# A change to a kernel

A Trainium2 kernel in raw Bass. Each change is traced through the code before it is run; then its result is given, and at the end why.

## The inputs

From the reference program:

~~~python
D_MODEL = 1024
BATCH = 1
SEQ = 512
DEPTH = 1
HEAD_DIM = 64
ROPE_THETA = 10000.0
NORM_EPS = 1e-6
NEG = -1e30
NSA_HEADS = 12
NSA_KV_GROUPS = 3
NSA_HPG = NSA_HEADS // NSA_KV_GROUPS
CMP_BLOCK = 32
CMP_STRIDE = 16
CMP_HIDDEN = 256
SLC_BLOCK = 64
SLC_TOPK = 16
WIN_SIZE = 512
SLC_Q_BLOCK = 64
WIN_Q_BLOCK = 128
DIL_PAIRS = ((128, 1), (512, 4), (2048, 16))
DIL_GROUPS = len(DIL_PAIRS)
DIL_HPG = 4
DIL_HEADS = DIL_GROUPS * DIL_HPG
DIL_NKEYS = max(w // d + 1 for w, d in DIL_PAIRS)
DIL_Q_BLOCK = 128
D_FF = 4 * D_MODEL
Q_A_COLS = NSA_HEADS * HEAD_DIM
KV_A_COLS = NSA_KV_GROUPS * HEAD_DIM
GATE_A_COLS = 3 * NSA_HEADS
QKV_B_COLS = DIL_HEADS * HEAD_DIM
IN_SIZES = (Q_A_COLS, KV_A_COLS, KV_A_COLS, KV_A_COLS, KV_A_COLS, KV_A_COLS, KV_A_COLS,
            GATE_A_COLS, QKV_B_COLS, QKV_B_COLS, QKV_B_COLS, D_MODEL, D_MODEL)
IN_COLS = sum(IN_SIZES)
SPLIT_POINTS = tuple(int(c) for c in np.cumsum(IN_SIZES)[:-1])
DEPTH_2 = 2
DIFF_HEADS = 4
SB_HEADS = 8
def setup_inputs(seed=0):
    out = dict(first_inputs(seed))
    for name, value in second_inputs(seed + 1).items():
        if name != "x":
            out[name + "_2"] = value
    return out
def setup_inputs(seed=0):
    import zlib
    import numpy as np
    out = dict(_drawn_inputs(seed))
    spreads = {}
    factors = {'norm1_g': 8.0,
     'q_norm_a': 8.0,
     'k_norm_cmp': 8.0,
     'k_norm_slc': 8.0,
     'k_norm_win': 8.0,
     'cmp_k_pos': 4.713,
     'q_norm_b': 8.0,
     'k_norm_b': 8.0,
     'norm2_g': 2.931,
     'norm_attn_2': 4.731,
     'b_gate_2': 8.0,
     'diff_lambda_2': 5.814,
     'diff_subln_2': 29.142,
     'norm_ffn_2': 4.293,
     'norm_final_2': 7.961}
    for name, (base, spread) in spreads.items():
        noise = np.random.default_rng([zlib.crc32(name.encode()), seed]).standard_normal(out[name].shape)
        drawn = base * np.exp(spread * noise) if base else spread * noise
        out[name] = __import__('jax').numpy.asarray(drawn.astype(out[name].dtype))
    for name, factor in factors.items():
        out[name] = (out[name] * factor).astype(out[name].dtype)
    return out
~~~

## The kernel

This version passes the check below. Parts that the changes do not touch are left out, as marked.

~~~python
from contextlib import ExitStack
import concourse.bass as bass
from concourse import mybir
F32 = mybir.dt.float32
F32R = mybir.dt.float32r
BF16 = mybir.dt.bfloat16
ALU = mybir.AluOpType
ACT = mybir.ActivationFunctionType
AX_X = mybir.AxisListType.X
P = 128
S = 512
D = 1024
QT = S // P
KT = D // P
HD = 64
HALF = HD // 2
# ... lines 17 to 23 stand in the diff
CMP_N, CMP_PAD, CMP_STRIDE, CMP_LEN = 31, 32, 16, 32
CMP_HID = 256
DIL_GROUPS, DIL_HPG = 3, 4
BLK = 4
RAW_RING, SPLIT_RING = 2, 3
# ... lines 29 to 31 left out
N_MASK = 7
# ... lines 33 to 35 left out
M_ALL = N_MASK * P + QT * CMP_PAD
class Block:
    def __init__(self, pieces, split=True):
        self.pieces, self.split = pieces, split
        self.kts = max(p[5] + p[2] for p in pieces)
        self.width = max(p[6] + p[4] for p in pieces)
class Panel:
    def __init__(self, blocks, width, kts=None, rope=None, turn=False, twice=False, query=False, dest=None, tile0=0,
                 col=0, src=None, up=False, group=0, tiles=0, split_at=None):
        self.blocks, self.width, self.kts = blocks, width, kts
        self.rope, self.turn, self.twice, self.query = rope, turn, twice, query
        self.dest, self.tile0, self.col, self.src = dest, tile0, col, src
# ... lines 48 to 52 left out
        at, ps = 0, []
# ... lines 54 to 58 left out
    return Panel(blocks, at, kts=kts, **what)
def make_plan():
    w = "w_in"
    qa, kc, ks, vs, kw, vw, gn = 0, 768, 1152, 1344, 1536, 1728, 1920
# ... lines 63 to 66 left out
            panel([(w, qa, 512)], rope=G_QA, dest="qa", tile0=0, query=True),
            panel([(w, qa + 512, 256)], rope=G_QA, dest="qa", tile0=4, query=True),
            panel([(w, ks, 192)], rope=G_KS, dest="ks", tile0=0, twice=True),
            panel([(w, kw, 192)], rope=G_KW, dest="kw", tile0=0, twice=True),
# ... lines 71 to 115 left out
    for kind, panels, how in first + layer:
# ... lines 117 to 130 left out
def attention_units(who):
    units, sets = [], 0
    for i in range(QT):
# ... lines 134 to 146 stand in the diff
                for g in range(DIL_GROUPS):
                    for hh in range(2):
                        j0 = max(0, i - 1) if g == 0 else 0
                        off, own = ((BAND, CAUSAL), (MOD4, MOD4C), (MOD16, MOD16C))[g]
                        units.append(dict(i=i, h=g * DIL_HPG + h0 + hh, br=g, set=sets, slot=g * 2 + hh, size=6, vd=HD,
                                          head0=h0, width=(i + 1 - j0) * P, j0=j0, nj=i + 1 - j0,
                                          masks=[((j - j0) * P, own if j == i else off) for j in range(j0, i + 1)]))
                sets += 1
        if who == "diff":
            for h0 in range(0, 4, 2):
                for hh in range(2):
                    for c in range(2):
                        units.append(dict(i=i, h=(h0 + hh) * 2 + c, br=c, set=sets, slot=hh * 2 + c, size=4, vd=P,
                                          head0=h0, width=w, j0=0, nj=i + 1, masks=diag))
                sets += 1
        if who == "stick":
            for h in range(8):
# ... lines 164 to 169 stand in the diff
    stages = first + layer
    blocks, n_split, n_direct = [], 0, 0
    layer_block0 = None
    for n, (kind, panels, how) in enumerate(stages):
# ... lines 174 to 184 left out
        last = n == len(first) - 1 or n == len(stages) - 1 or stages[n + 1][0] == "compress"
# ... lines 186 to 188 left out
    def adds(stage):
        kind, panels, how = stage
# ... lines 191 to 205 left out
        if kind == "attend":
            units, sets = attention_units(how["who"])
            n = len(units)
            a.update(scores=n, probs=n, probs_turned=n, pT_act=n // 2, pT_dve=n // 2, outs=n, combined=sets)
            if how["who"] == "stick":
# ... lines 211 to 216 stand in the diff
                a.update(lam_dots=1, lam_exps=1)
        if kind == "subln":
            a.update(squares=1, mean=1, root=1, roped=1)
# ... lines 220 to 230 left out
        a.update(split_blocks=spl)
# ... lines 232 to 235 left out
    for n, st in enumerate(stages):
# ... lines 237 to 241 left out
    def value(st, name, n, loop):
        v = st[2]["base"].get(name, 0) + n
        return v if loop is None else v + loop * per_layer[name]
    with ExitStack() as ctx:
        def sb(name, shape, dt=F32, scope=ctx):
            return scope.enter_context(nc.sbuf_tensor(name, shape, dt))
# ... lines 248 to 255 left out
        masks = sb("masks", [P, M_ALL], BF16)
        ident_b = sb("ident_b", [P, P], BF16)
        gains = sb("gains", [P, 6, HD])
        gcos, gsin = sb("gcos", [P, QT, HD]), sb("gsin", [P, QT, HD])
        small = sb("small", [P, 192])
# ... lines 261 to 263 left out
        pos_col = sb("pos_col", [P, 2, 16])
# ... lines 265 to 273 stand in the diff
            stage_s, stage_t = sb("stage_s", [P, QT, BANK], F32, r), sb("stage_t", [P, QT, BANK], F32, r)
            stage_u = sb("stage_u", [P, QT, BANK], F32, r)
        with ExitStack() as r:
# ... lines 277 to 287 stand in the diff
            stick_after = sb("stick_after", [P, 2, BANK], F32, r)
        sb("mid_space", [P, 2 * KT * S])
        dest = {}
        with ExitStack() as r:
# ... lines 292 to 298 stand in the diff
                                       sb("hid_h", [P, 2, 192], F32, r2))
                cmp_b = sb("cmp_b", [P, 2, 2], F32, r2)
                kc_n, kc_t = sb("kc_n", [P, HD], F32, r2), sb("kc_t", [P, HD], F32, r2)
                kc_u = sb("kc_u", [P, 2 * HD], F32, r2)
            with ExitStack() as r2:
                y_nsa = sb("y_nsa", [P, QT, 768], F32, r2)
        with ExitStack() as r:
            dest["qb"], dest["kb"] = sb("q_dil", [P, 6, S], F32, r), sb("k_dil", [P, 6, S], F32, r)
            v_dil = sb("v_dil", [P, QT, 768], F32, r)
# ... lines 308 to 320 stand in the diff
        with ExitStack() as r:
            gate_T = sb("gate_T", [P, 16, S], F32, r)
            part_a, part_b = sb("part_a", [P, 2, S], F32, r), sb("part_b", [P, 2, S], F32, r)
# ... lines 324 to 328 left out
        ps = [ctx.enter_context(nc.psum_tensor(f"bank{b}", [P, BANK], F32)) for b in range(8)]
# ... lines 330 to 334 left out
        setup = sem("setup")
# ... lines 336 to 342 stand in the diff
        stored = sem("stored")
        block = ctx.enter_context(nc.Block())
        def staging(st):
            return dict(nsa=(stage_s, stage_t, stage_u), dil=stage_dil, diff=(stage_s, stage_t, stage_u),
# ... lines 347 to 363 left out
        class Splitter:
            def __init__(self, eng, which):
                self.eng, self.which, self.next = eng, which, 0
            def upto(self, st, n, loop):
                while self.next < min(n, st[2]["spl_ahead"]):
# ... lines 369 to 371 left out
                    if self.which == "hi":
                        self.eng.wait_ge(landed[b.raw % RAW_RING], landing(b, loop))
                        if b.spl >= SPLIT_RING:
                            self.eng.wait_ge(products, of_blocks(b.spl - SPLIT_RING + 1, 4, loop))
                        nc.scalar.activation(w_hi[:, slot, 0:n_el], raw[:, b.raw % RAW_RING, 0:n_el],
                                             ACT.Copy).then_inc(w_hi_ready, 1)
                    else:
                        self.eng.wait_ge(w_hi_ready, of_blocks(b.spl + 1, 1, loop))
# ... lines 380 to 396 left out
        def bufs(who):
            return dict(nsa=nsa_bufs, dil=dil_bufs, diff=two_bufs, stick=two_bufs)[who]
# ... lines 399 to 411 stand in the diff
            def loads(bs, loop):
# ... lines 413 to 429 left out
        def _(act):
            spl = Splitter(act, "hi")
            def norm(st, loop):
                for i in range(QT):
                    if i:
                        act.wait_ge(sm["squares"], value(st, "squares", i, loop))
                    nc.scalar.activation(square_junk[:, :], x_sb[:, i, :], ACT.Square,
                                         accum_out=small[:, i:i + 1]).then_inc(sm["squares"], 1)
# ... lines 438 to 444 left out
            def proj(st, loop):
# ... lines 446 to 462 left out
                for k, p in enumerate(panels):
# ... lines 464 to 470 left out
                    for i in range(QT):
# ... lines 472 to 479 left out
                        elif p.twice and not roped:
# ... lines 481 to 483 left out
                            ins = nc.scalar.activation(pair[:, :, 1, :], heads, ACT.Copy)
                        else:
                            to = stage_s if roped else stage_u
                            scale = HD ** -0.5 if p.query and not (roped and p.rope >= 0) else 1.0
                            ins = nc.scalar.activation(to[:, i, 0:p.width], b[:, 0:p.width], ACT.Copy, scale=scale)
                        ins.then_inc(sm["staged"], 1)
# ... lines 490 to 503 left out
            def compress(st, loop):
                for kv in range(2):
# ... lines 506 to 517 stand in the diff
                probs, pT, parts = bufs(who)
# ... lines 519 to 525 stand in the diff
                        src = ps[s % 4][:, 0:W]
                        if s >= 4:
                            act.wait_ge(sm["probs_turned"], value(st, "probs_turned", s - 3, loop))
                        if who == "stick":
                            if s >= 2:
                                act.wait_ge(sm["stick_scan"], value(st, "stick_scan", s - 1, loop))
                            act.wait_ge(sm["scores"], value(st, "scores", s + 1, loop))
# ... lines 533 to 551 stand in the diff
                act.wait_ge(sm["mean"], value(st, "mean", 1, loop))
                nc.scalar.activation(small[:, 16:32], small[:, 16:32], ACT.Sqrt).then_inc(sm["root"], 1)
            def gates(st, loop):
                for k, p in enumerate(st[1]):
                    spl.upto(st, last_block(p) + SPLIT_RING, loop)
                    for q in range(4):
                        act.wait_ge(products, bank_count(p, q, loop))
                        t = 4 * k + q
                        nc.scalar.activation(gate_T[:, t, :], ps[bank_set(k) + q][:, :], ACT.Sigmoid,
                                             bias=bgate[:, t:t + 1] if st[2]["bias"] else 0.0
                                             ).then_inc(sm["gated"], 1)
            def mix(st, loop):
                for k, p in enumerate(st[1]):
                    spl.upto(st, last_block(p) + SPLIT_RING, loop)
                    for q in range(2):
                        t = 2 * k + q
                        act.wait_ge(sm["mixed"], value(st, "mixed", t + 1, loop))
                        nc.scalar.activation(h_hi[:, t, :], part_a[:, t % 2, :],
                                             ACT.Copy).then_inc(sm["split_hi"], 1)
            def add(st, loop):
# ... lines 572 to 627 left out
        def _(pool):
# ... lines 629 to 717 left out
            pool.dma_start(g_final[:, :], A["norm_final_2"].unsqueeze(0).to_broadcast([P, D])).then_inc(consts_in, 16)
        @block.vector
        def _(dve):
# ... lines 721 to 728 left out
            def norm(st, loop):
                dve.wait_ge(sm["squares"], value(st, "squares", QT, loop))
                nc.vector.tensor_scalar(small[:, 4:8], small[:, 0:4], 1.0 / D, EPS, ALU.mult,
                                        ALU.add).then_inc(sm["mean"], 1)
                dve.wait_ge(sm["root"], value(st, "root", 1, loop))
                nc.vector.reciprocal(small[:, 0:4], small[:, 4:8])
                dve.drain()
# ... lines 736 to 738 left out
            def proj(st, loop):
                stage_s, stage_t, stage_u = staging(st)
# ... lines 741 to 746 stand in the diff
                    if p.rope is None:
# ... lines 748 to 755 left out
                    if p.rope != now:
# ... lines 757 to 770 left out
                        dve.drain()
# ... lines 772 to 805 left out
            def compress(st, loop):
# ... lines 807 to 827 left out
                dve.drain()
                nc.vector.tensor_tensor(kc_t[n, :], kc_n[n, :], kc_n[n, :], ALU.mult)
                dve.drain()
                nc.vector.tensor_reduce(small[n, 0:1], kc_t[n, :], AX_X, ALU.add)
                dve.drain()
                nc.vector.tensor_scalar(small[n, 1:2], small[n, 0:1], 1.0 / HD, EPS, ALU.mult,
                                        ALU.add).then_inc(sm["mean"], 1)
                dve.wait_ge(sm["root"], value(st, "root", 1, loop))
                nc.vector.reciprocal(small[n, 2:3], small[n, 1:2])
                dve.drain()
                nc.vector.scalar_tensor_tensor(kc_n[n, :], kc_n[n, :], small[n, 2:3], gains[n, G_KC, :], ALU.mult,
                                               ALU.mult)
                dve.drain()
# ... lines 841 to 843 left out
                dve.drain()
                nc.vector.tensor_tensor(kc_n[n, :], kc_n[n, :], tables[n, C_COSC:C_COSC + HD], ALU.mult)
                dve.drain()
                nc.vector.tensor_tensor(kc_u[n, 0:HD], kc_n[n, :], kc_t[n, :], ALU.add)
                nc.vector.tensor_tensor(kc_u[n, HD:P], kc_n[n, :], kc_t[n, :], ALU.add).then_inc(sm["roped"], 1)
                shut = g_nsa[:, 0, :].rearrange("p (h b) -> p h b", b=3)[:, :, 0]
                nc.vector.tensor_scalar(shut, shut, tables[:, C_VALID:C_VALID + 1], None, ALU.mult)
# ... lines 851 to 858 stand in the diff
                    dve.drain()
                    nc.vector.tensor_tensor(small[:, 0:6].rearrange("p (g h) -> p g h", g=3),
                                            small[:, 8:10].unsqueeze(1).to_broadcast([P, 3, 2]),
# ... lines 862 to 878 stand in the diff
                    dve.drain()
                    nc.vector.tensor_reduce(small[:, 30:32], small[:, 24:30].rearrange("p (g h) -> p h g", g=3), AX_X,
                                            ALU.add)
# ... lines 882 to 888 stand in the diff
                    nc.vector.reciprocal(w[:, 0:4], den[:, 0:4])
                    dve.drain()
                    odd = w[:, 1:4:2]
                    nc.vector.tensor_scalar(odd, odd, sub_col[:, 2:3], None, ALU.mult)
                dve.drain()
                cols = n * u["vd"]
                nc.vector.tensor_tensor(parts[:, 0:cols].rearrange("p (n d) -> p n d", n=n),
                                        bank[:, 0:cols].rearrange("p (n d) -> p n d", n=n),
                                        w[:, 0:n].unsqueeze(2).to_broadcast([P, n, u["vd"]]),
                                        ALU.mult).then_inc(sm["combined"], 1)
                dve.drain()
                if who == "diff":
                    pr = parts[:, 0:512].rearrange("p (h c d) -> p h c d", h=2, c=2)
# ... lines 902 to 908 stand in the diff
            def attend(st, loop):
# ... lines 910 to 918 stand in the diff
                    nc.vector.tensor_tensor(prod, lam[:, :, 0, :], lam[:, :, 1, :], ALU.mult)
                    dve.drain()
                    nc.vector.tensor_reduce(small[:, 0:2], prod, AX_X, ALU.add).then_inc(sm["lam_dots"], 1)
                    dve.wait_ge(sm["lam_exps"], value(st, "lam_exps", 1, loop))
                    nc.vector.tensor_tensor(sub_col[:, 3:4], small[:, 3:4], small[:, 2:3], ALU.subtract)
                    dve.drain()
# ... lines 925 to 931 stand in the diff
                        if who == "stick":
                            dve.wait_ge(sm["probs"], value(st, "probs", s + 1, loop))
                            if s >= 2:
                                dve.wait_ge(sm["stick_weights"], value(st, "stick_weights", s - 1, loop))
# ... lines 936 to 952 stand in the diff
                y = y_two[:, :, :].rearrange("p i n -> p (i n)")
                nc.vector.tensor_tensor(sq, y, y, ALU.mult)
                dve.drain()
                nc.vector.tensor_reduce(small[:, 0:16], sq.rearrange("p (n d) -> p n d", d=P), AX_X,
                                        ALU.add).then_inc(sm["squares"], 1)
                dve.drain()
                nc.vector.tensor_scalar(small[:, 16:32], small[:, 0:16], 1.0 / P, EPS, ALU.mult,
                                        ALU.add).then_inc(sm["mean"], 1)
                dve.wait_ge(sm["root"], value(st, "root", 1, loop))
                nc.vector.reciprocal(small[:, 32:48], small[:, 16:32])
                dve.drain()
# ... lines 964 to 1052 left out
        def _(pe):
# ... lines 1054 to 1099 left out
                            pe.wait_ge(sm["turned"], value(st, "turned", tiles - 3, loop))
# ... lines 1101 to 1125 left out
            def compress(st, loop):
                b0 = st[1][0].blocks
                for kv in range(2):
                    if kv:
                        pe.wait_ge(sm["hidden"], value(st, "hidden", 1, loop))
                    for half in range(2):
# ... lines 1132 to 1134 left out
                        for ht in range(2):
                            for k in range(8):
# ... lines 1137 to 1140 left out
                                ins = nc.tensor.matmul(ps[2 + ht][:, 0:1], w[:, k, ht * P:(ht + 1) * P],
                                                       pos_col[:, kv, kt:kt + 1], start=kt == 0, stop=kt == 15)
                        ins.then_inc(direct_used, 1)
                    ins = nc.tensor.matmul(ps[7][0:2, 0:2], ident[:, 0:2], ident[:, 0:2], start=True, stop=True)
                    ins.then_inc(sm["hidden_ps"], 1)
                pe.wait_ge(sm["hidden"], value(st, "hidden", 1, loop))
                for ht in range(2):
                    ins = nc.tensor.matmul(ps[4][0:96, 0:HD], hid_h[:, 0, ht * 96:ht * 96 + 96], w2_sb[:, 0, ht, :],
# ... lines 1149 to 1159 stand in the diff
                                    ident[0:96, 0:96]).then_inc(sm["turned_ps"], 1)
            def operands(who, u):
                i, h, br = u["i"], u["h"], u["br"]
                r = slice(HD * (h % 2), HD * (h % 2) + HD)
                n, kn = slice(i * P, (i + 1) * P), slice(u["j0"] * P, (i + 1) * P)
# ... lines 1165 to 1174 stand in the diff
                            lambda j: v_dil[:, j, h * HD:(h + 1) * HD])
                c = (h // 2) * P if who == "diff" else h * HD
                return dest["dq"][r, h // 2, n], dest["dk"][r, h // 2, kn], lambda j: v_two[:, j, c:c + u["vd"]]
            def attend(st, loop):
# ... lines 1179 to 1198 stand in the diff
                            pe.wait_ge(sm["stick_weights"], value(st, "stick_weights", t + 1, loop))
                        else:
                            pe.wait_ge(sm["probs"], value(st, "probs", t + 1, loop))
                        if t >= 2:
                            if t % 2:
                                pe.wait_ge(sm["pT_dve"], value(st, "pT_dve", t // 2, loop))
# ... lines 1205 to 1231 stand in the diff
                    if k >= 2:
                        pe.wait_ge(sm["gated"], value(st, "gated", 4 * (k - 1), loop))
                    gemm(st, p, bank_set(k), h_hi, h_lo, False, loop)
            def mix(st, loop):
                for k, p in enumerate(st[1]):
                    cut, k_at, base = p.split_at, 0, bank_set(k)
                    if k >= 2:
                        pe.wait_ge(sm["parts"], value(st, "parts", 2 * (k - 1), loop))
                    for b in p.blocks:
                        pe.wait_ge(w_lo_ready, of_blocks(b.spl + 1, 1, loop))
                        slot = b.spl % SPLIT_RING
                        hi, lo = view(w_hi, slot, b), view(w_lo, slot, b)
                        parts = [(0, 0, cut), (2, cut, KT)]
                        parts = [(o, max(a, k_at), min(e, k_at + b.kts), a, e) for o, a, e in parts]
                        parts = [x for x in parts if x[1] < x[2]]
                        for o, ka, kb, a, e in parts:
                            for q in range(2):
                                n = slice(q * P, (q + 1) * P)
                                for kt in range(ka, kb):
# ... lines 1251 to 1253 left out
                                    for m, (l, r) in enumerate(ops):
                                        ins = nc.tensor.matmul(ps[base + o + q][:, :], l, r,
# ... lines 1256 to 1322 left out
    masks = np.concatenate([np.where(m, 0.0, NEG) for m in seen], 1).astype(np.float32)
# ... lines 1324 to 1326 left out
    return dict(tables=tables, masks=masks, lam_inits=lam)
# ... lines 1328 to 1342 left out
~~~

## The check

Each version is built for the chip and then run in the instruction-level simulator with its race detector on. The run must end, and the outputs must be finite and agree with the reference within bounds. A version can fail by a data race, a semaphore race, a deadlock, NaN or inf, wrong values, a read of memory that it has not written, or a refusal by the build. The simulator fills memory that was never written with NaN and refuses most reads of bytes that still belong to an earlier tile.

## Change 1, to the kernel above

~~~diff
--- before.py
+++ after.py
@@ -17,7 +17,8 @@
 EPS = 1e-6
 BANK = 512
 NEG = -1e30
-FF1 = 4 * D
+CMP_HEADS = 4
+LAG_TURN, LAG_OUT = 3, 5
 FF2 = 2816
 LAYERS = 2
 NSA_HEADS, NSA_GROUPS = 12, 3
@@ -134,13 +135,15 @@
         w = (i + 1) * P
         diag = [(i * P, CAUSAL)]
         if who == "nsa":
-            for h0 in range(0, NSA_HEADS, 2):
-                for br in range(3):
-                    for hh in range(2):
-                        h = h0 + hh
-                        units.append(dict(i=i, h=h, br=br, set=sets, slot=br * 2 + hh, size=6, vd=HD, head0=h0,
-                                          width=CMP_PAD if br == 0 else w, j0=0, nj=1 if br == 0 else i + 1,
-                                          masks=[(0, N_MASK + i)] if br == 0 else diag))
+            for h0 in range(0, NSA_HEADS, CMP_HEADS):
+                units.append(dict(i=i, h=h0, br=0, set=sets, slot=0, size=CMP_HEADS, vd=HD, head0=h0, cmp=True,
+                                  width=P, j0=0, nj=1))
+                sets += 1
+            for h0 in range(0, NSA_HEADS, 4):
+                for br in range(2):
+                    for hh in range(4):
+                        units.append(dict(i=i, h=h0 + hh, br=br, set=sets, slot=br * 4 + hh, size=8, vd=HD, head0=h0,
+                                          width=w, j0=0, nj=i + 1, masks=diag))
                 sets += 1
         if who == "dil":
             for h0 in range(0, DIL_HPG, 2):
@@ -164,6 +167,16 @@
                 units.append(dict(i=i, h=h, br=0, set=sets, slot=h, size=8, vd=HD, head0=0,
                                   width=w, j0=0, nj=i + 1, masks=[(i * P, STRICT)]))
             sets += 1
+    sizes = [0] * sets
+    for u in units:
+        u.setdefault("cmp", False)
+        sizes[u["set"]] = 0 if u["cmp"] else 1
+    plain = [o for o in range(sets) if sizes[o]]
+    for s, u in enumerate(units):
+        n = plain.index(u["set"]) if not u["cmp"] else 0
+        u["place"] = n % 4
+        u["before"] = plain[n - 4] if n >= 4 else None
+        u["ends_set"] = s == len(units) - 1 or units[s + 1]["set"] != u["set"]
     return units, sets
 def build(nc, A, out):
     first, layer = make_plan()
@@ -211,6 +224,8 @@
                 a.update(stick_scan=n, stick_weights=n)
             else:
                 a.update(negmax=n)
+            if how["who"] == "nsa":
+                a.update(cmp_den=3 * QT)
             if how["who"] == "dil":
                 a.update(lse_gap=sets, lse_exp=sets)
             if how["who"] == "diff":
@@ -265,9 +280,11 @@
         w2_sb = sb("w2_sb", [P, 2, 2, HD])
         lam_in = sb("lam_in", [P, 4 * HD])
         lam_init = sb("lam_init", [P, 2])
-        negmax_t = sb("negmax_t", [P, 2, 8])
-        den_t = sb("den_t", [P, 2, 8])
+        negmax_t = sb("negmax_t", [P, 4, 8])
+        den_t = sb("den_t", [P, 4, 8])
         ident = tables[:, C_ID:C_ID + P]
+        def four(t):
+            return [t[:, n, :] for n in range(4)]
         with ExitStack() as r:
             m_hi, m_lo = sb("m_hi", [P, KT, S], F32R, r), sb("m_lo", [P, KT, S], F32R, r)
         with ExitStack() as r:
@@ -277,11 +294,14 @@
             h_nat = sb("h_nat", [P, QT, D], F32, r)
             square_junk = sb("square_junk", [P, D], F32, r)
         with ExitStack() as r:
-            nsa_bufs = (sb("nsa_probs", [P, 4, BANK], F32, r), sb("nsa_pT", [P, 2, BANK], F32, r),
+            nsa_bufs = (sb("nsa_probs", [P, 4, BANK], F32, r), four(sb("nsa_pT", [P, 4, BANK], F32, r)),
                         sb("nsa_parts", [P, 512], F32, r))
+            cmp_x = sb("cmp_x", [P, NSA_GROUPS, P], F32, r)
         with ExitStack() as r:
             sb("m_hi_six", [P, 6, S], F32, r)
             dil_pT = sb("dil_pT", [P, 2, BANK], F32, r)
+            sb("m_lo_six", [P, 6, S], F32, r)
+            dil_pT2 = sb("dil_pT2", [P, 2, BANK], F32, r)
         with ExitStack() as r:
             sb("m_hi_first", [P, 4, S], F32, r)
             stick_rem = sb("stick_rem", [P, 2, BANK], F32, r)
@@ -292,7 +312,7 @@
             dest["qa"], dest["ks"], dest["kw"] = (sb("q_nsa", [P, 6, S], F32, r), sb("k_slc", [P, 3, S], F32, r),
                                                   sb("k_win", [P, 3, S], F32, r))
             v_nsa, g_nsa = sb("v_nsa", [P, QT, 384], F32, r), sb("g_nsa", [P, QT, 36], F32, r)
-            kc_T, vc = sb("kc_T", [P, 96], F32, r), sb("vc", [CMP_PAD, 3, HD], F32, r)
+            kc_T, vc = sb("kc_T", [P, 3, 2, CMP_PAD], F32, r), sb("vc", [P, 3, CMP_HEADS, HD], F32, r)
             with ExitStack() as r2:
                 cmp_in = sb("cmp_in", [P, 6, S + 16], F32, r2)
                 hid_z, hid_s, hid_h = (sb("hid_z", [P, 192], F32, r2), sb("hid_s", [P, 192], F32, r2),
@@ -308,13 +328,13 @@
             with ExitStack() as r2:
                 stage_dil = tuple(sb(f"stage_dil_{n}", [P, QT, 256], F32, r2) for n in "stu")
             with ExitStack() as r2:
-                dil_bufs = (sb("dil_probs", [P, 4, BANK], F32, r2), dil_pT,
+                dil_bufs = (sb("dil_probs", [P, 4, BANK], F32, r2), [dil_pT[:, 0, :], dil_pT[:, 1, :], dil_pT2[:, 0, :], dil_pT2[:, 1, :]],
                             sb("dil_parts", [P, 512], F32, r2))
                 y_dil = sb("y_dil", [P, QT, 256], F32, r2)
         with ExitStack() as r:
             dest["dq"], dest["dk"] = sb("q_two", [P, 4, S], F32, r), sb("k_two", [P, 4, S], F32, r)
             v_two = sb("v_two", [P, QT, 512], F32, r)
-            two_bufs = (sb("two_probs", [P, 4, BANK], F32, r), sb("two_pT", [P, 2, BANK], F32, r),
+            two_bufs = (sb("two_probs", [P, 4, BANK], F32, r), four(sb("two_pT", [P, 4, BANK], F32, r)),
                         sb("two_parts", [P, 512], F32, r))
             y_two = sb("y_two", [P, QT, 512], F32, r)
             stage_two = two_bufs[0]
@@ -336,7 +356,7 @@
         names = ("squares mean root scaled turned_ps turned split_hi split_lo staged crossed roped hidden_ps hidden "
                  "gate_arg gate_sig cmp_ps cmp_v cmp_bias scores probs probs_turned pT_act pT_dve outs combined "
                  "stick_scan stick_weights negmax lse_gap lse_exp lam_dots lam_exps gated parts mixed added "
-                 "acted out_ready").split()
+                 "acted out_ready cmp_den").split()
         sm = {n: sem(n) for n in names}
         sm["stage_end"] = stage_end
         sm["direct_used"] = direct_used
@@ -399,13 +419,10 @@
         def evac(eng, st, loop, units, t, pT, copy, args, name):
             u = units[t]
             eng.wait_ge(sm["probs_turned"], value(st, "probs_turned", t + 1, loop))
-            if t >= 2:
-                eng.wait_ge(sm["outs"], value(st, "outs", t - 1, loop))
-            if u["width"] == CMP_PAD:
-                o, i = pT[0:CMP_PAD, t % 2, 0:P], ps[4 + t % 2][0:CMP_PAD, 0:P]
-            else:
-                o, i = pT[:, t % 2, 0:u["nj"] * P], ps[4 + t % 2][:, 0:u["nj"] * P]
-            copy(o, i, *args).then_inc(sm[name], 1)
+            if t >= 4:
+                eng.wait_ge(sm["outs"], value(st, "outs", t - 3, loop))
+            n = slice(0, u["nj"] * P)
+            copy(pT[t % 4][:, n], ps[4 + t % 2][:, n], *args).then_inc(sm[name], 1)
         @block.sync
         def _(sp):
             sp.dma_start(x_sb[:, :, :], A["x"][0].rearrange("(i p) n -> p i n", p=P)).then_inc(x_in, 16)
@@ -506,12 +523,19 @@
                     act.wait_ge(sm["gate_arg"], value(st, "gate_arg", kv + 1, loop))
                     nc.scalar.activation(hid_s[:, :], hid_s[:, :], ACT.Sigmoid).then_inc(sm["gate_sig"], 1)
                 act.wait_ge(sm["cmp_ps"], value(st, "cmp_ps", 2, loop))
-                nc.scalar.activation(vc[:, :, :], ps[5][0:CMP_PAD, 0:192].rearrange("p (g d) -> p g d", g=3),
-                                     ACT.Copy).then_inc(sm["cmp_v"], 1)
+                for n in range(CMP_HEADS):
+                    r = slice(n * CMP_PAD, (n + 1) * CMP_PAD)
+                    ins = nc.scalar.activation(vc[r, :, n, :], ps[5][r, 0:192].rearrange("p (g d) -> p g d", g=3),
+                                               ACT.Copy)
+                ins.then_inc(sm["cmp_v"], 1)
                 act.wait_ge(sm["mean"], value(st, "mean", 1, loop))
                 nc.scalar.activation(small[0:96, 1:2], small[0:96, 1:2], ACT.Sqrt).then_inc(sm["root"], 1)
                 act.wait_ge(sm["turned_ps"], value(st, "turned_ps", 1, loop))
-                nc.scalar.activation(kc_T[:, :], ps[6][:, 0:96], ACT.Copy).then_inc(sm["turned"], 1)
+                for n in range(2):
+                    r = slice(n * HD, (n + 1) * HD)
+                    ins = nc.scalar.activation(kc_T[r, :, n, :],
+                                               ps[6][r, 0:96].rearrange("p (g c) -> p g c", g=3), ACT.Copy)
+                ins.then_inc(sm["turned"], 1)
             def attend(st, loop):
                 who = st[2]["who"]
                 units, sets = attention_units(who)
@@ -519,7 +543,7 @@
                 if who == "diff":
                     act.wait_ge(sm["lam_dots"], value(st, "lam_dots", 1, loop))
                     nc.scalar.activation(small[:, 2:4], small[:, 0:2], ACT.Exp).then_inc(sm["lam_exps"], 1)
-                for s in range(len(units) + 4):
+                for s in range(len(units) + LAG_OUT):
                     if s < len(units):
                         u = units[s]
                         W, o = u["width"], u["set"]
@@ -533,19 +557,23 @@
                             nc.scalar.activation(probs[:, s % 4, 0:W], src, ACT.Sigmoid)
                             nc.scalar.activation(stick_rem[:, s % 2, 0:W], src, ACT.Sigmoid,
                                                  scale=-1.0).then_inc(sm["probs"], 1)
+                        elif u["cmp"]:
+                            act.wait_ge(sm["negmax"], value(st, "negmax", s + 1, loop))
+                            nc.scalar.activation(probs[:, s % 4, 0:W], cmp_x[:, u["h"] // CMP_HEADS, :],
+                                                 ACT.Exp).then_inc(sm["probs"], 1)
                         else:
-                            if u["slot"] == 0 and o >= 2:
-                                act.wait_ge(sm["combined"], value(st, "combined", o - 1, loop))
+                            if u["slot"] == 0 and u["before"] is not None:
+                                act.wait_ge(sm["combined"], value(st, "combined", u["before"] + 1, loop))
                             act.wait_ge(sm["negmax"], value(st, "negmax", s + 1, loop))
                             nc.scalar.activation(probs[:, s % 4, 0:W], src, ACT.Exp,
-                                                 bias=negmax_t[:, o % 2, u["slot"]:u["slot"] + 1],
-                                                 accum_out=den_t[:, o % 2, u["slot"]:u["slot"] + 1]
+                                                 bias=negmax_t[:, u["place"], u["slot"]:u["slot"] + 1],
+                                                 accum_out=den_t[:, u["place"], u["slot"]:u["slot"] + 1]
                                                  ).then_inc(sm["probs"], 1)
-                    t = s - 2
+                    t = s - LAG_TURN
                     if 0 <= t < len(units) and t % 2 == 0:
                         evac(act, st, loop, units, t, pT, nc.scalar.activation, (ACT.Copy,), "pT_act")
-                    if who == "dil" and s >= 3 and s - 3 < len(units) and units[s - 3]["slot"] == 5:
-                        o = units[s - 3]["set"]
+                    if who == "dil" and s >= 2 and s - 2 < len(units) and units[s - 2]["ends_set"]:
+                        o = units[s - 2]["set"]
                         act.wait_ge(sm["lse_gap"], value(st, "lse_gap", o + 1, loop))
                         nc.scalar.activation(small[:, 0:6], small[:, 0:6], ACT.Exp).then_inc(sm["lse_exp"], 1)
             def subln(st, loop):
@@ -741,6 +769,8 @@
                 n_root, n_rope, staged, tiles, now, prev = 0, 0, 0, 0, None, None
                 if st is first[1]:
                     nc.vector.memset(cmp_in[:, :, S - 1:S + 16], 0.0)
+                    nc.vector.memset(kc_T[:, :, :, :], 0.0)
+                    nc.vector.memset(vc[:, :, :, :], 0.0)
                 for k, p in enumerate(st[1]):
                     spl.upto(st, last_block(p) + SPLIT_RING, loop)
                     staged += QT
@@ -851,8 +881,10 @@
             def combine(st, loop, who, u, half):
                 o, i, h0, n = u["set"], u["i"], u["head0"], u["size"]
                 probs, pT, parts = bufs(who)
-                bank, den, nm = ps[6 + o % 2], den_t[:, o % 2, :], negmax_t[:, o % 2, :]
-                w = small[:, 16:22]
+                bank, den, nm = ps[6 + o % 2], den_t[:, u["place"], :], negmax_t[:, u["place"], :]
+                if u["cmp"]:
+                    den = small[:, 64 + u["h"]:64 + u["h"] + CMP_HEADS]
+                w = small[:, 16:24]
                 if who == "dil" and half == 0:
                     nc.vector.tensor_reduce(small[:, 8:10], nm[:, 0:6].rearrange("p (g h) -> p h g", g=3), AX_X,
                                             ALU.min)
@@ -862,17 +894,25 @@
                                             nm[:, 0:6].rearrange("p (g h) -> p g h", g=3),
                                             ALU.subtract).then_inc(sm["lse_gap"], 1)
                     return
-                dve.wait_ge(sm["outs"], value(st, "outs", u["last"] + 1, loop))
+                dve.wait_ge(sm["outs"], value(st, "outs", u["at"] + 1, loop))
                 if who == "stick":
                     nc.vector.tensor_copy(y_two[:, i, :], bank[:, :]).then_inc(sm["combined"], 1)
                     return
                 if who == "nsa":
-                    nc.vector.reciprocal(small[:, 10:16], den[:, 0:6])
+                    gate = g_nsa[:, i, :].rearrange("p (h b) -> p b h", b=3)
+                    nc.vector.reciprocal(small[:, 8:8 + n], den[:, 0:n])
                     dve.drain()
-                    nc.vector.tensor_tensor(w.rearrange("p (b h) -> p b h", b=3),
-                                            small[:, 10:16].rearrange("p (b h) -> p b h", b=3),
-                                            g_nsa[:, i, 3 * h0:3 * h0 + 6].rearrange("p (h b) -> p b h", b=3),
-                                            ALU.mult)
+                    if u["cmp"]:
+                        nc.vector.tensor_tensor(w[:, 0:n], small[:, 8:8 + n], gate[:, 0, h0:h0 + n], ALU.mult)
+                        dve.drain()
+                        nc.vector.tensor_tensor(y_nsa[:, i, h0 * HD:(h0 + n) * HD].rearrange("p (n d) -> p n d", n=n),
+                                                bank[:, 0:n * HD].rearrange("p (n d) -> p n d", n=n),
+                                                w[:, 0:n].unsqueeze(2).to_broadcast([P, n, HD]),
+                                                ALU.mult).then_inc(sm["combined"], 1)
+                        return
+                    nc.vector.tensor_tensor(w.rearrange("p (b h) -> p b h", b=2),
+                                            small[:, 8:16].rearrange("p (b h) -> p b h", b=2),
+                                            gate[:, 1:3, h0:h0 + 4], ALU.mult)
                 if who == "dil":
                     dve.wait_ge(sm["lse_exp"], value(st, "lse_exp", o + 1, loop))
                     nc.vector.tensor_tensor(small[:, 24:30], small[:, 0:6], den[:, 0:6], ALU.mult)
@@ -882,7 +922,7 @@
                     dve.drain()
                     nc.vector.reciprocal(small[:, 32:34], small[:, 30:32])
                     dve.drain()
-                    nc.vector.tensor_tensor(w.rearrange("p (g h) -> p g h", g=3),
+                    nc.vector.tensor_tensor(w[:, 0:6].rearrange("p (g h) -> p g h", g=3),
                                             small[:, 0:6].rearrange("p (g h) -> p g h", g=3),
                                             small[:, 32:34].unsqueeze(1).to_broadcast([P, 3, 2]), ALU.mult)
                 if who == "diff":
@@ -902,7 +942,13 @@
                     nc.vector.tensor_tensor(y_two[:, i, h0 * P:(h0 + 2) * P].rearrange("p (h d) -> p h d", h=2),
                                             pr[:, :, 0, :], pr[:, :, 1, :], ALU.add)
                     return
-                y = (y_nsa if who == "nsa" else y_dil)[:, i, h0 * HD:(h0 + 2) * HD]
+                if who == "nsa":
+                    y = y_nsa[:, i, h0 * HD:(h0 + 4) * HD]
+                    for br in range(2):
+                        nc.vector.tensor_tensor(y, y, parts[:, 256 * br:256 * br + 256], ALU.add)
+                        dve.drain()
+                    return
+                y = y_dil[:, i, h0 * HD:(h0 + 2) * HD]
                 nc.vector.tensor_tensor(y, parts[:, 0:128], parts[:, 128:256], ALU.add)
                 dve.drain()
                 nc.vector.tensor_tensor(y, y, parts[:, 256:384], ALU.add)
@@ -910,9 +956,8 @@
                 who = st[2]["who"]
                 units, sets = attention_units(who)
                 pT = bufs(who)[1]
-                last = {u["set"]: s for s, u in enumerate(units)}
-                for u in units:
-                    u["last"] = last[u["set"]]
+                for s, u in enumerate(units):
+                    u["at"] = s
                 if who == "diff":
                     lam = lam_in[:, :].rearrange("p (a b d) -> p a b d", a=2, b=2)
                     prod = bufs(who)[2][:, 0:2 * HD].rearrange("p (a d) -> p a d", a=2)
@@ -925,7 +970,7 @@
                     nc.vector.tensor_tensor(sub_col[:, 2:3], sub_col[:, 3:4], lam_init[:, 0:1], ALU.subtract)
                     nc.vector.tensor_tensor(sub_col[:, 1:2], sub_col[:, 0:1], lam_init[:, 1:2], ALU.mult)
                     dve.drain()
-                for s in range(len(units) + 5):
+                for s in range(len(units) + LAG_OUT + 1):
                     if s < len(units):
                         u = units[s]
                         W, o = u["width"], u["set"]
@@ -936,17 +981,34 @@
                             rem = stick_rem[:, s % 2, 0:W][:, ::-1]
                             nc.vector.tensor_tensor_scan(stick_after[:, s % 2, 0:W][:, ::-1], rem, rem, 1.0,
                                                          ALU.mult, ALU.min).then_inc(sm["stick_scan"], 1)
+                        elif u["cmp"]:
+                            dve.wait_ge(sm["scores"], value(st, "scores", s + 1, loop))
+                            maps = ps[s % 4][:, 0:W].rearrange("p (h c) -> p h c", c=CMP_PAD)
+                            g = u["h"] // CMP_HEADS
+                            nm = small[:, 80 + CMP_HEADS * g:80 + CMP_HEADS * (g + 1)]
+                            nc.vector.tensor_reduce(nm, maps, AX_X, ALU.max, negate=True)
+                            dve.drain()
+                            nc.vector.tensor_tensor(cmp_x[:, g, :].rearrange("p (h c) -> p h c", c=CMP_PAD), maps,
+                                                    nm.unsqueeze(2).to_broadcast([P, CMP_HEADS, CMP_PAD]),
+                                                    ALU.add).then_inc(sm["negmax"], 1)
                         else:
                             dve.wait_ge(sm["scores"], value(st, "scores", s + 1, loop))
-                            nc.vector.tensor_reduce(negmax_t[:, o % 2, u["slot"]:u["slot"] + 1], ps[s % 4][:, 0:W],
+                            nc.vector.tensor_reduce(negmax_t[:, u["place"], u["slot"]:u["slot"] + 1], ps[s % 4][:, 0:W],
                                                     AX_X, ALU.max, negate=True).then_inc(sm["negmax"], 1)
-                    t = s - 2
+                    if 1 <= s <= len(units) and units[s - 1]["cmp"]:
+                        u = units[s - 1]
+                        dve.wait_ge(sm["probs"], value(st, "probs", s, loop))
+                        nc.vector.tensor_reduce(small[:, 64 + u["h"]:64 + u["h"] + CMP_HEADS],
+                                                bufs(who)[0][:, (s - 1) % 4, 0:u["width"]].rearrange(
+                                                    "p (h c) -> p h c", c=CMP_PAD), AX_X,
+                                                ALU.add).then_inc(sm["cmp_den"], 1)
+                    t = s - LAG_TURN
                     if 0 <= t < len(units) and t % 2 == 1:
                         evac(dve, st, loop, units, t, pT, nc.vector.tensor_copy, (), "pT_dve")
-                    if who == "dil" and 0 <= s - 2 < len(units) and units[s - 2]["slot"] == 5:
-                        combine(st, loop, who, units[s - 2], 0)
-                    c = s - 4
-                    if 0 <= c < len(units) and c == units[c]["last"]:
+                    if who == "dil" and 0 <= s - 1 < len(units) and units[s - 1]["ends_set"]:
+                        combine(st, loop, who, units[s - 1], 0)
+                    c = s - LAG_OUT - 1
+                    if 0 <= c < len(units) and units[c]["ends_set"]:
                         combine(st, loop, who, units[c], 1)
             def subln(st, loop):
                 sq = bufs("diff")[0][:, :, :].rearrange("p a b -> p (a b)")
@@ -1149,11 +1211,12 @@
                                            start=ht == 0, stop=ht == 1)
                 ins.then_inc(sm["cmp_ps"], 1)
                 pe.wait_ge(sm["hidden"], value(st, "hidden", 2, loop))
-                for g in range(3):
-                    for ht in range(2):
-                        ins = nc.tensor.matmul(ps[5][0:CMP_PAD, g * HD:(g + 1) * HD],
-                                               hid_h[:, 1, ht * 96 + g * 32:ht * 96 + g * 32 + 32], w2_sb[:, 1, ht, :],
-                                               start=ht == 0, stop=ht == 1)
+                for copy in range(CMP_HEADS):
+                    for g in range(3):
+                        for ht in range(2):
+                            ins = nc.tensor.matmul(ps[5][copy * CMP_PAD:(copy + 1) * CMP_PAD, g * HD:(g + 1) * HD],
+                                                   hid_h[:, 1, ht * 96 + g * 32:ht * 96 + g * 32 + 32],
+                                                   w2_sb[:, 1, ht, :], start=ht == 0, stop=ht == 1)
                 ins.then_inc(sm["cmp_ps"], 1)
                 pe.wait_ge(sm["roped"], value(st, "roped", 1, loop))
                 nc.tensor.transpose(ps[6][:, 0:96], kc_u[0:96, :],
@@ -1165,10 +1228,8 @@
                 if who == "nsa":
                     g = h // (NSA_HEADS // NSA_GROUPS)
                     q = dest["qa"][r, h // 2, n]
-                    if br == 0:
-                        return q, kc_T[r, g * CMP_PAD:(g + 1) * CMP_PAD], lambda j: vc[:, g, :]
-                    k = dest["ks" if br == 1 else "kw"][r, g, kn]
-                    c = 192 * (br - 1) + g * HD
+                    k = dest["ks" if br == 0 else "kw"][r, g, kn]
+                    c = 192 * br + g * HD
                     return q, k, lambda j: v_nsa[:, j, c:c + HD]
                 if who == "dil":
                     return (dest["qb"][r, h // 2, n], dest["kb"][r, h // 2, kn],
@@ -1179,20 +1240,30 @@
                 who = st[2]["who"]
                 units, sets = attention_units(who)
                 probs, pT, _ = bufs(who)
-                for s in range(len(units) + 3):
+                for s in range(len(units) + LAG_OUT):
                     if s < len(units):
                         u = units[s]
-                        q, k, _v = operands(who, u)
                         if s >= 4:
                             pe.wait_ge(sm["probs"], value(st, "probs", s - 3, loop))
-                        nc.tensor.matmul(ps[s % 4][:, 0:u["width"]], q, k, start=True, stop=False)
-                        for n, (c, m) in enumerate(u["masks"]):
-                            wdt = CMP_PAD if m >= N_MASK else P
-                            m0 = m * P if m < N_MASK else N_MASK * P + (m - N_MASK) * CMP_PAD
-                            ins = nc.tensor.matmul(ps[s % 4][:, c:c + wdt], ident_b[:, :], masks[:, m0:m0 + wdt],
-                                                   start=False, stop=n == len(u["masks"]) - 1)
+                        if u["cmp"]:
+                            m0 = N_MASK * P + u["i"] * CMP_PAD
+                            nc.tensor.matmul(ps[s % 4][:, 0:u["width"]].rearrange("p (h c) -> p h c", c=CMP_PAD),
+                                             ident_b[:, :], masks[:, m0:m0 + CMP_PAD].unsqueeze(1).to_broadcast(
+                                                 [P, CMP_HEADS, CMP_PAD]), start=True, stop=False)
+                            for n in range(CMP_HEADS // 2):
+                                ins = nc.tensor.matmul(ps[s % 4][:, 2 * n * CMP_PAD:2 * (n + 1) * CMP_PAD],
+                                                       dest["qa"][:, u["h"] // 2 + n, u["i"] * P:(u["i"] + 1) * P],
+                                                       kc_T[:, u["h"] // CMP_HEADS, :, :].rearrange("p a c -> p (a c)"),
+                                                       start=False, stop=n == CMP_HEADS // 2 - 1)
+                        else:
+                            q, k, _v = operands(who, u)
+                            nc.tensor.matmul(ps[s % 4][:, 0:u["width"]], q, k, start=True, stop=False)
+                            for n, (c, m) in enumerate(u["masks"]):
+                                ins = nc.tensor.matmul(ps[s % 4][:, c:c + P], ident_b[:, :],
+                                                       masks[:, m * P:(m + 1) * P],
+                                                       start=False, stop=n == len(u["masks"]) - 1)
                         ins.then_inc(sm["scores"], 1)
-                    t = s - 2
+                    t = s - LAG_TURN
                     if 0 <= t < len(units):
                         u = units[t]
                         if who == "stick":
@@ -1205,27 +1276,30 @@
                             else:
                                 pe.wait_ge(sm["pT_act"], value(st, "pT_act", t // 2, loop))
                         for j in range(u["nj"]):
-                            if u["width"] == CMP_PAD:
-                                ins = nc.tensor.transpose(ps[4 + t % 2][0:CMP_PAD, 0:P], probs[:, t % 4, 0:CMP_PAD],
-                                                          ident)
-                            else:
-                                ins = nc.tensor.transpose(ps[4 + t % 2][:, j * P:(j + 1) * P],
-                                                          probs[:, t % 4, j * P:(j + 1) * P], ident)
+                            ins = nc.tensor.transpose(ps[4 + t % 2][:, j * P:(j + 1) * P],
+                                                      probs[:, t % 4, j * P:(j + 1) * P], ident)
                         ins.then_inc(sm["probs_turned"], 1)
-                    v = s - 3
+                    v = s - LAG_OUT
                     if 0 <= v < len(units):
                         u = units[v]
-                        values = operands(who, u)[2]
+                        if u["cmp"]:
+                            pe.wait_ge(sm["cmp_den"], value(st, "cmp_den", u["i"] * 3 + u["h"] // CMP_HEADS + 1, loop))
                         if v % 2:
                             pe.wait_ge(sm["pT_dve"], value(st, "pT_dve", v // 2 + 1, loop))
                         else:
                             pe.wait_ge(sm["pT_act"], value(st, "pT_act", v // 2 + 1, loop))
                         if u["slot"] == 0 and u["set"] >= 2:
                             pe.wait_ge(sm["combined"], value(st, "combined", u["set"] - 1, loop))
-                        o = ps[6 + u["set"] % 2][:, u["slot"] * u["vd"]:(u["slot"] + 1) * u["vd"]]
-                        for j in range(u["nj"]):
-                            l = pT[0:CMP_PAD, v % 2, 0:P] if u["width"] == CMP_PAD else pT[:, v % 2, j * P:(j + 1) * P]
-                            ins = nc.tensor.matmul(o, l, values(u["j0"] + j), start=j == 0, stop=j == u["nj"] - 1)
+                        if u["cmp"]:
+                            ins = nc.tensor.matmul(ps[6 + u["set"] % 2][:, 0:CMP_HEADS * HD], pT[v % 4][:, 0:P],
+                                                   vc[:, u["h"] // CMP_HEADS, :, :].rearrange("p h d -> p (h d)"),
+                                                   start=True, stop=True)
+                        else:
+                            values = operands(who, u)[2]
+                            o = ps[6 + u["set"] % 2][:, u["slot"] * u["vd"]:(u["slot"] + 1) * u["vd"]]
+                            for j in range(u["nj"]):
+                                ins = nc.tensor.matmul(o, pT[v % 4][:, j * P:(j + 1) * P], values(u["j0"] + j),
+                                                       start=j == 0, stop=j == u["nj"] - 1)
                         ins.then_inc(sm["outs"], 1)
             def gates(st, loop):
                 for k, p in enumerate(st[1]):
~~~

### Trace

1. Hunks in order.
   - Constants: `FF1` goes; `CMP_HEADS`, `LAG_TURN` 3 and `LAG_OUT` 5 arrive.
   - `attention_units`: nsa gets 3 one-unit compressed sets, then 3 sets of 8 per `i`, plus `place`, `before`, `ends_set`.
   - `adds`: `cmp_den` = 12.
   - Buffers: `negmax_t`/`den_t` have 4 places, pT has 4 slots, and `cmp_x`, `dil_pT2`, wider `kc_T` and `vc` appear.
   - `evac`: depth 4.
   - Compress: ACT, DVE and PE build block-diagonal `kc_T` and `vc`.
   - Attend on ACT, DVE and PE: new lags, a cmp branch, and banks 0-7 as before.
   - lists attend; `combine`: nsa split in two, `small` 8:24 and 64:76.

2. Unit counts. Nsa has 3 + 24 = 27 units per `i`, 108 in all, and 6 sets per `i`, 24 in all. `pT_act=n // 2` gives 54 even units. A cmp unit increments `scores`, `negmax`, `probs`, `probs_turned` and `outs` once each. `cmp_den` gets 3 per `i`, matching `3 * QT`. The PE wait is `i*3 + h//4 + 1`: 1, 2, 3 for `i`=0 and 12 last. Counts close.

3. Base region space. `m_hi` and `m_lo` take 32768 bytes, which `mid_space` reserves. Nsa: 8192 + 8192 + 2048 + 1536 = 19968. Dil: 12288 + 4096 + 12288 + 4096 = 32768 exactly. Both fit. `dil_pT2` lands on `m_lo` tiles 6 and 7, and tiles 0-5 of both halves stay held for the nsa result.

4. Middle region. Two-layer scope: 16384 + 8192 + 18432 + 8192 = 51200, equal to dil's 36864 + 10240 + 4096 = 51200. Nsa persistent: 12288 + 12288 + 6144 + 576 + 768 + 3072 = 35136. The compress scope adds 12672 + 768 + 768 + 1536 + 16 + 256 + 256 + 512, reaching 51920. Growth over dil is about 720 bytes, and `negmax_t`/`den_t` add 128. The full sum needs left-out lines, so a refusal for space is not shown.

5. Are the zero blocks of `kc_T` and `vc` written before they are read? `nc.vector.memset(kc_T[:, :, :, :], 0.0)` and the one for `vc` run in `first[1]`. ACT's `vc` copy waits on `cmp_ps` 2, behind `hidden` 2, which follows the memsets. The `kc_T` copy waits on `turned_ps`, behind `roped` from the DVE. Nsa is outside the layer loop, so no second zeroing is needed.

6. Compress values. PE writes `ps[5]` at partitions 0, 32, 64 and 96 with M = 32, all legal column starts. Each start/stop pair ends before the next, so a cleared bit harms no open sum. ACT copies quadrant n to `vc[r, :, n, :]`. `kc_u` holds the key twice, so `ps[6]` rows 64-127 repeat rows 0-63 and fill `kc_T[64:128, :, 1, :]`. The block diagonal is right.

7. Cmp scores. The mask matmul opens columns 0:128 with `start=True`. Then n=0 adds heads h, h+1 to columns 0:64 and n=1 adds h+2, h+3 to 64:128. `qa[:, h//2 + n]` has the even head in partitions 0:64, as `kc_T` expects. Is columns 0:64 lacking `stop` a fault? The Trainium skill's PSUM page says the last flag has no observable effect and that a matmul without first adds where the bit is set. The mask matmul set it.

8. Softmax. `tensor_reduce(nm...)`, drain, then `cmp_x` from one PSUM input and one SBUF input, which is legal. A fully masked row gives about -1e30 minus itself, 0, exp 1, sum 32, then the gate closed by `C_VALID`: finite. Transposed probs have partition (head, c), and `vc` maps it to head*64+d. The output is 256 columns.

9. Can ACT overwrite a cmp `probs` slot while DVE still sums it? DVE reads unit 0 at iteration 1. ACT reuses slot 0 at unit 4 after `negmax` 5, incremented by a later DVE instruction at iteration 4. The Vector queue is strict FIFO and the next operation does not start until the pipe empties, so the increment follows the read. For a next cmp set, `cmp_x[:, g, :]` differs by g. Across `i`, DVE's `scores` wait implies ACT's earlier `probs`.

10. PE banks 6 and 7. v=2 (set 2, s=7) waits `combined` 1, given by DVE at s=6 from `outs` 1 (PE s=5). v=3 (set 3, s=8) waits 2, given by DVE at s=7, which needs `scores` 8 from PE s=7. No cycle. In the middle, with v opening a set after one of size z, DVE combines set-2 at iteration v-z+5, at most v+4; PE is at v+5. The last unit, 107, is output at s=112 in range(113) and combined at s=113 in range(114).

11. The pT ring. Evac of t=4 waits `outs` 1; PE outputs unit 0 at s=5, evac is at s=7. PE's transpose t=3 waits `pT_dve` 1 (unit 1). Output v=0 waits `pT_act` 1. ACT unit 4 waits `probs_turned` 1, from PE s=3. These close for every variant.

12. `den_t` places. Nsa's fifth plain set waits `plain[0] + 1` = 4 combines, sets 0-3: right. Diff set n starts at 4n and set n-4 is combined at DVE iteration 4n-7. `negmax_t` reuse is behind `scores`, which is behind the old `probs`. Closes.

13. Dil staging. A set ending at e has half 0 at e+1, ACT exp at e+2, half 1 at e+6, and the next half 0 at e+7. `small[:, 0:6]` survives until half 1 reads it.

14. Nsa combine. Reciprocal into `small[:, 8:16]`, drain, gates `gate[:, 1:3, h0:h0 + 4]` as (2, 4), drain, parts of 512 columns, drain, then two adds with drains. `y_nsa` is first written by the cmp combine of the same `i`, in earlier sets, with drains between. `small` 64:76 and 80:92 do not meet 8:24. For diff and stick, the slices `w[:, 0:4]` and the bank copy still fit.

15. Aliasing at stage ends. `nsa_parts` now lies on `m_lo` tile 0 and `cmp_x` on tile 1. Their last readers are DVE adds followed by a drain and ACT Exps covered by `probs`; the split of `y_nsa` must come later. The stage waits are in left-out lines. Whether another line used `FF1` or the old pT shape is also left out.

16. Weighing. No fault is established. The riskiest new access is the DVE sum of a cmp `probs` slot, closed by `act.wait_ge(sm["negmax"], value(st, "negmax", s + 1, loop))` in the reusing unit. Residual risks are the growth in bytes and the unseen use of `FF1`. The forecast is a pass.

Verdict before the run: it passes the check (chance of passing: 80 in 100).

### Result

The version failed with a data race.

~~~text
RaceCondition: Single-core race (core 0)
READ(negmax_t) without proper synchronization with prior op WRITE(negmax_t) which is DVE instruction #464, but this READ is only synchronized with DVE instructions through #463.
Prior Instruction I-5635 : DVE TensorReduce wait:S[scores]>=114 out=[dt.float32@negmax_t_set+5:[[32, 128], [1, 1]]] in=[dt.float32@bank1_set:[[512, 128], [1, 128]]] op=AluOpType.max axis=AxisListType.X negate=True  update:S[negmax]++1
Current Instruction I-5640 : DVE TensorReduce out=[dt.float32@small_set+8:[[192, 128], [1, 2]]] in=[dt.float32@negmax_t_set:[[32, 128], [1, 2], [2, 3]]] op=AluOpType.min axis=AxisListType.X 
~~~

## Trying a fix

The message sets two Vector instructions against each other. I-5635, #464, writes `negmax_t` offset 5: place 0, slot 5. Its `scores` wait of 114 is nsa's 108 plus 6, so it is dil's unit 5. I-5640 is the `ALU.min` reduce of half 0 into `small[:, 8:10]`, ordered only through #463. Half 0 formerly ran at `s - 2`, just after the DVE evac of that same odd unit; its `probs_turned` wait implied `probs`, hence `negmax`. The change calls `combine(st, loop, who, units[s - 1], 0)`, while evac handles `s - LAG_TURN`: at s=6, unit 3, not 5. Queue order does not make the write visible. A repair must complete the maxima before half 0 reads them. A drain inside that branch covers every set without a count or another lag.

~~~diff
--- before.py
+++ after.py
@@ -887,4 +887,5 @@
                 w = small[:, 16:24]
                 if who == "dil" and half == 0:
+                    dve.drain()
                     nc.vector.tensor_reduce(small[:, 8:10], nm[:, 0:6].rearrange("p (g h) -> p h g", g=3), AX_X,
                                             ALU.min)
~~~

The drain follows the slot 5 reduce in the Vector stream, so all six maxima are complete before either read of `nm`. It adds no semaphore, count or storage and cannot wait on another engine. The nsa sums that the Vector engine makes itself are already ordered through `cmp_den` and `outs`. The stop came in dil's first set, so later dil, diff and stick units remain untested; that hidden risk is the main doubt. Chance of passing: 85 in 100.

The patched version passed the check.

The run bears out the cause: with the drain, the whole check passes, the dil, diff and stick units left untested before included. The patched version was not run on a chip. The patch cures the fault by finishing the maxima before `nm[:, 0:6]` is read. `LAG_TURN`, `LAG_OUT` and half 0's `s - 1` stay.

## Why change 1 failed

The deciding rule is the message's: Vector queue order alone does not order a read after a write.

On a chip, the Trainium skill's VectorE page calls such a read unsafe, but measured that one intervening DVE operation removes the staleness. Every set ends at s-1 = 6k+5, so t = 6k+3 is odd and an evacuation always intervenes. By that measurement only the checker objects (not run on a chip).

The trace in hindsight. Step 13 missed the fault. Its statement "`small[:, 0:6]` survives until half 1 reads it" is true, but it tested only the staging of `small` and never asked what orders half 0's read of `nm[:, 0:6]` after the slot-5 write one iteration earlier. The first line of half 0 is a reduce with no drain ahead of it in the failing version, and the printed lags showed that the evacuation no longer covers the same unit.

Step 9 leaned on "the next operation does not start until the pipe empties" to order DVE accesses. The clause is too wide: the same skill page lets a next operation that is not held start earlier, and warns that this flush does not make a same-engine read-after-write safe. Step 9's case is a Vector read before an ACT overwrite that waits on a later Vector increment, which the patched version keeps, but the rule does not carry over to half 0's read, which no wait or drain orders after the slot-5 write. Step 12 considered `negmax_t` only for reuse by later writes, not for its Vector reader. Step 16 therefore named the wrong access as the riskiest and forecast a pass.

To carry over. When a software-pipeline lag changes, recheck each same-engine Vector read-after-write that had no drain: find the wait that formerly covered the producer through another engine and recount it at the new lag.
